# A change to a kernel

A Trainium2 kernel in raw Bass. Each change is traced through the code before it is run; then its result is given, and at the end why.

## The inputs

From the reference program:

~~~python
D_MODEL = 1024
BATCH = 1
SEQ = 1024
DEPTH = 1
DEC_BATCH = 8
DEC_SEQ = 8
PAST_LEN = 1024
PAGE_SIZE = 128
D_CONV = D_MODEL // 2
CONV_WIDTH = 3
N_HEADS = 8
HEAD_DIM = 64
D_ATT = N_HEADS * HEAD_DIM
D_FF = 4 * D_MODEL
Q_BLOCK = 128
RMS_EPS = 1e-6
SB_BIAS_INIT = -8.0
SPLIT_POINTS = (D_CONV, 2 * D_CONV, 3 * D_CONV,
                3 * D_CONV + D_ATT, 3 * D_CONV + 2 * D_ATT, 3 * D_CONV + 3 * D_ATT,
                3 * D_CONV + 3 * D_ATT + D_MODEL)
D_IN = 3 * D_CONV + 3 * D_ATT + 2 * D_MODEL
kernel_name = "hybrid_shortconv_stickbreaking_step"
_drawn_inputs = setup_inputs
def setup_inputs(seed: int = 0) -> dict:
    key = jax.random.key(seed)
    ks = jax.random.split(key, 20)
    n_pages = PAST_LEN // PAGE_SIZE
    n_used = DEC_BATCH * n_pages
    n_pool = n_used + n_used // 4
    f32 = jnp.float32
    x_prompt = jax.random.normal(ks[0], (BATCH, SEQ, D_MODEL), f32)
    x_sample = jax.random.normal(ks[1], (DEC_BATCH, DEC_SEQ, D_MODEL), f32)
    cache_k = jax.random.normal(ks[2], (DEPTH, n_pool, PAGE_SIZE, N_HEADS, HEAD_DIM), f32)
    cache_v = jax.random.normal(ks[3], (DEPTH, n_pool, PAGE_SIZE, N_HEADS, HEAD_DIM), f32)
    state_conv = jax.random.normal(ks[4], (DEPTH, DEC_BATCH, CONV_WIDTH - 1, D_CONV), f32)
    page_table = jax.random.permutation(ks[5], n_pool)[:n_used].astype(jnp.int32).reshape(DEC_BATCH, n_pages)
    norm1_w = 1.0 + 0.02 * jax.random.normal(ks[6], (DEPTH, D_MODEL), f32)
    w_in = jax.random.normal(ks[7], (DEPTH, D_MODEL, D_IN), f32) * D_MODEL ** -0.5
    conv_w = jax.random.normal(ks[8], (DEPTH, CONV_WIDTH, D_CONV), f32) * CONV_WIDTH ** -0.5
    w_proj_conv = jax.random.normal(ks[9], (DEPTH, D_CONV, D_MODEL), f32) * D_CONV ** -0.5
    w_proj_attn = jax.random.normal(ks[10], (DEPTH, D_ATT, D_MODEL), f32) * D_ATT ** -0.5
    att_bias = SB_BIAS_INIT + 0.1 * jax.random.normal(ks[16], (DEPTH, N_HEADS), f32)
    w_out = jax.random.normal(ks[11], (DEPTH, D_MODEL, D_MODEL), f32) * D_MODEL ** -0.5
    norm2_w = 1.0 + 0.02 * jax.random.normal(ks[12], (DEPTH, D_MODEL), f32)
    w_up = jax.random.normal(ks[13], (DEPTH, D_MODEL, D_FF), f32) * D_MODEL ** -0.5
    w_down = jax.random.normal(ks[14], (DEPTH, D_FF, D_MODEL), f32) * D_FF ** -0.5
    norm_f_w = 1.0 + 0.02 * jax.random.normal(ks[15], (D_MODEL,), f32)
    return {"x_prompt": x_prompt, "x_sample": x_sample, "cache_k": cache_k, "cache_v": cache_v,
            "state_conv": state_conv, "page_table": page_table, "norm1_w": norm1_w, "w_in": w_in,
            "conv_w": conv_w, "w_proj_conv": w_proj_conv, "w_proj_attn": w_proj_attn,
            "att_bias": att_bias, "w_out": w_out,
            "norm2_w": norm2_w, "w_up": w_up, "w_down": w_down, "norm_f_w": norm_f_w}
def setup_inputs(seed=0):
    import zlib
    import numpy as np
    out = dict(_drawn_inputs(seed))
    spreads = {}
    factors = {'cache_k': 5.94,
     'cache_v': 4.694,
     'w_proj_attn': 4.687,
     'att_bias': 8.0,
     'norm2_w': 3.39,
     'norm_f_w': 2.846}
    for name, (base, spread) in spreads.items():
        noise = np.random.default_rng([zlib.crc32(name.encode()), seed]).standard_normal(out[name].shape)
        drawn = base * np.exp(spread * noise) if base else spread * noise
        out[name] = __import__('jax').numpy.asarray(drawn.astype(out[name].dtype))
    for name, factor in factors.items():
        out[name] = (out[name] * factor).astype(out[name].dtype)
    return out
~~~

## The kernel

This version passes the check below. Parts that the changes do not touch are left out, as marked.

~~~python
from contextlib import ExitStack
import concourse.bass as bass
from concourse import mybir
F32 = mybir.dt.float32
F32R = mybir.dt.float32r
I32 = mybir.dt.int32
ALU = mybir.AluOpType
ACT = mybir.ActivationFunctionType
P = 128
EPS = 1e-6
Z_MAX = 40.0
MASKED = -1e30
Q, K, V, C, U, B = range(6)
GRAN = 4
N_CONST = 23
N_STEPS = 79
CONV_STEPS = 7
def ds(start, size):
    return bass.ds(start, size)
def hybrid_layer(nc, x_prompt, x_sample, cache_k, cache_v, state_conv, page_table, norm1_w, w_in, conv_w,
                 w_proj_conv, w_proj_attn, att_bias, w_out, norm2_w, w_up, w_down, norm_f_w,
                 y_prompt, y_sample, k_prompt, v_prompt, conv_prompt, k_sample, v_sample, conv_sample):
    _, SEQ, D = x_prompt.shape
    NSEQ, NEW, _ = x_sample.shape
    _, N_POOL, PAGE, NH, HD = cache_k.shape
    N_PAGES = page_table.shape[1]
    DC = state_conv.shape[3]
    D_FF = w_up.shape[2]
    SMP = NSEQ * NEW
    NTOK = SEQ + SMP
    KT = D // P
    NB = SEQ // P
    NPAIR = NH * HD // P
    PAST = N_PAGES * PAGE
    KEYS = PAST + SMP
    NQ = D_FF // D
    NITER = NSEQ // 2
    assert PAGE == P and 2 * HD == P and DC == NPAIR * P and NB == 8 and PAST == 8 * P and 2 * NEW * NSEQ == P
    CH = [(0, 364), (364, 728), (728, NTOK)]
    COL = {Q: 3 * DC, K: 3 * DC + D // 2, V: 3 * DC + D, C: DC, U: 2 * DC, B: 0}
    COL_GC, COL_GA = 3 * DC + 3 * NH * HD, 3 * DC + 3 * NH * HD + D
# ... lines 42 to 52 left out
    def rows(w):
        return w.rearrange("o (k p) n -> p (o k) n", p=P)
    win, wpc, wpa, wo, wup, wdn = map(rows, (w_in, w_proj_conv, w_proj_attn, w_out, w_up, w_down))
    ctx = ExitStack()
    with ctx:
        cursor = [(nc.sbuf_base + 31) // 32 * 32]
        def place(name, shape, dt, at=None):
            size = 4
            for n in shape[1:]:
                size *= n
            off = cursor[0] if at is None else at
            if at is None:
                cursor[0] += (size + 31) // 32 * 32
            return nc.alloc_sbuf_tensor_at(name, shape, dt, offset=off)
# ... lines 67 to 74 left out
        cw = place("cw", [P, NPAIR * 3], F32)
# ... lines 76 to 81 left out
        WIDE = KT * NTOK
# ... lines 83 to 89 left out
        br = place("br", [P, WIDE], F32)
# ... lines 91 to 96 left out
        CW = 364
# ... lines 98 to 100 left out
        CWB = -(-4 * CW // 32) * 32
        XIN = r4 + 4 * NTOK + CWB
# ... lines 103 to 107 left out
        NY = 3
# ... lines 109 to 119 left out
        NV = 2 + SEQ + NSEQ * (2 + NEW)
        vcu = place("vcu", [P, NV], F32)
        NZ, NT = 4, 4
# ... lines 123 to 130 left out
        ROWS = NPAIR * 2 * NEW
        NWIN = 2 * NPAIR
        WIN = P + 2 * NEW
# ... lines 134 to 145 left out
        def f32(t):
            return t.bitcast(F32)
        def blocks(t, n=P):
            return t.rearrange("p (k n) -> p k n", n=n)
        ps = ctx.enter_context(nc.psum_tensor("ps", [P, 8 * 512], F32))
        def bank(b, a=0, e=512):
            return ps[:, b * 512 + a:b * 512 + e]
        ZB, TURN, AVB = 3, 5, 7
        credits = []
        def sem(name, credit=0):
            s = ctx.enter_context(nc.semaphore(name))
            if credit:
                credits.append((s, credit))
            return s
# ... lines 160 to 173 left out
        dense_free = sem("dense_free", 3)
# ... lines 175 to 186 left out
        state_in = sem("state_in")
        pad_made, conv_step = sem("pad_made"), sem("conv_step")
# ... lines 189 to 209 left out
        step_done = sem("step_done")
        step_free = sem("step_free", 6)
        y_hi, y_lo, sq_made, ssq_made = (sem(n) for n in ("y_hi", "y_lo", "sq_made", "ssq_made"))
        rms_sum, rms_root, rms_made = sem("rms_sum"), sem("rms_root"), sem("rms_made")
        s_made, h_hi, h_lo = (sem(n) for n in ("s_made", "h_hi", "h_lo"))
        wf_in = sem("wf_in")
        f_turned, f_squared, f_mean, f_root, f_rec, y_made = (sem(n) for n in ("f_turned", "f_squared", "f_mean", "f_root", "f_rec", "y_made"))
        y_out = [sem(f"y_out{s}") for s in range(NY)]
        UNITS = 2 * NB
        def width(u):
            return (u % NB + 1) * P
        def groups(u):
            n = width(u) // P
            return [(a, min(a + GRAN, n)) for a in range(0, n, GRAN)]
        order = []
        dense = iter([(k, c) for k in range(6) for c in range(3)])
        def dense_step():
            order.append(("dense", *next(dense)))
        def unit_slot(n):
            def has(u):
                return 0 <= u < UNITS
            if has(n + 1):
                order.append(("logits", n + 1))
            if has(n):
                order.append(("softplus", n))
            if has(n - 1):
                order.append(("suffix", n - 1))
            if has(n - 4):
                order.append(("out", n - 4))
            if has(n - 3):
                order.extend(("low", n - 3, j) for j in range(len(groups(n - 3))))
            if has(n + 1):
                order.append(("cap", n + 1))
            if has(n - 1):
                order.append(("weights", n - 1))
            if has(n - 2):
                order.extend(("turn", n - 2, j) for j in range(len(groups(n - 2))))
            dense_half(n)
            if has(n - 3):
                order.extend(("av", n - 3, j) for j in range(len(groups(n - 3))))
        FIRST, LAST = -1, UNITS + 3
        N_LATE = 8
        late = []
        def work(n):
            return 2 * P + sum(width(u) for u in (n + 1, n - 1, n - 2, n - 3) if 0 <= u < UNITS)
        total = sum(work(n) for n in range(FIRST, LAST + 1))
        def dense_half(n):
            seen = sum(work(m) for m in range(FIRST, n + 1))
            while len(late) < 2 * N_LATE and seen * 2 * N_LATE >= (len(late) + 1) * total * 0.9:
                half = len(late) % 2
                chunk = next(dense) if half == 0 else late[-1][1:]
                late.append((("first_half", "second_half")[half], *chunk))
                order.append(late[-1])
        for _ in range(7):
            dense_step()
        order.append(("k_out", 0))
        unit_slot(-1)
        dense_step()
        order += [("k_out", 1), ("k_out", 2)]
        unit_slot(0)
        dense_step()
        dense_step()
        order += [("v_out", j) for j in range(3)]
# ... lines 273 to 275 left out
        TURNS = [e for e in order if e[0] in ("k_out", "v_out", "turn")]
        turn_no = {e: n for n, e in enumerate(TURNS)}
        N_TURN = len(TURNS)
        W_TURNS = [e for e in order if e[0] == "turn"]
        w_no = {e: n for n, e in enumerate(W_TURNS)}
        N_W = len(W_TURNS)
        assert N_TURN % 2 == 0 and N_W % NT == 0 and UNITS % NZ == 0
        N_DENSE = 18
        P1_DENSE = NPAIR * N_DENSE
        S_TURNS = 4 * GRAN + 3 + 2
        K_TURNS = 4 * GRAN
        def key_use(j):
            return 0 if isinstance(j, int) and j == 0 else j * 2 - 1
        def value_use(j, last):
            return 2 * NITER - 1 if last else j * 2 + 2
        def newest_keys(j, last):
            return j if last else j + 1
        def out_use(j):
            return 0 if isinstance(j, int) and j == 0 else j - 1
        def turns_before(j):
            return 0 if isinstance(j, int) and j == 0 else S_TURNS - K_TURNS
        def s_weights_turned(j, last):
            return j * S_TURNS + (K_TURNS if last else 2 * K_TURNS)
        def apart(eng):
            eng.sem_inc(passed, 1)
        def p1a_done(eng):
            eng.wait_ge(o_made, NPAIR * NB + 1)
            eng.wait_ge(dense_free, P1_DENSE + 3)
            eng.wait_ge(turned_used, NPAIR * N_W + NT)
            for s in range(2):
                eng.wait_ge(stage_out[s], 48 * NPAIR + 1)
            eng.wait_ge(cu_out, 16 * (1 + NSEQ) * NPAIR + 1)
        block = ctx.enter_context(nc.Block())
        @block.sync
        def _(sp_):
            def weight_tile(t, slot, views, wait):
                sp_.wait_ge(w_split, wait)
                apart(sp_)
                dst = blocks(raw[slot])
                for half, view in enumerate(views):
                    sp_.dma_start(dst[:, half * 4:half * 4 + 4, :], view).then_inc(raw_in[slot], 16)
            def halves(w, k0, col):
                return [w[:, k0 + 4 * s:k0 + 4 * s + 4, ds(col, P)] for s in range(2)]
            def row_block(it, s, b, view, n):
                sp_.wait_ge(x_turned, b + 1)
                apart(sp_)
                sp_.dma_start(xr[s][0:n, :], view).then_inc(x_in[s], 16)
# ... lines 323 to 326 left out
            def store_rows(i, tile, j):
                s = (3 * (tile == V) + j) % 2
                sp_.wait_ge(stage_made, i * 6 + 3 * (tile == V) + j + 1)
                apart(sp_)
                prompt, sample = kv_out[tile]
                if j < 2:
                    sp_.dma_start(prompt[:, j * GRAN:(j + 1) * GRAN, ds(i * P, P)], blocks(stage[s])).then_inc(stage_out[s], 16)
                else:
                    sp_.dma_start(sample[:, ds(i * P, P)], stage[s][0:SMP, 0:P]).then_inc(stage_out[s], 16)
# ... lines 336 to 364 left out
            def page_groups(j, src, use):
                for g in range(4):
                    sp_.wait_ge(page_used, use * 4 + g + 1)
                    apart(sp_)
                    numbers = [sp_.value_load(pages[0:1, ds(j * (2 * N_PAGES) + g * GRAN + n, 1)]) for n in range(GRAN)]
                    for n, page in enumerate(numbers):
                        sp_.dma_start(cache[g][:, n * NPAIR * P:(n + 1) * NPAIR * P].rearrange("p (o n) -> p o n", o=1),
                                      src[ds(page, 1), :, :].rearrange("o p n -> p o n")).then_inc(page_in[g], 16)
# ... lines 373 to 423 left out
            def step(ins):
                steps[0] += 1
                ins.then_inc(const_step, 1)
                pool.wait_ge(const_step, steps[0])
# ... lines 428 to 451 left out
            def split(t2, s, used):
                pool.wait_ge(raw_in[s], t2 * 32 + 32)
                if used is not None:
                    pool.wait_ge(*used)
                apart(pool)
                g.tensor_copy(wh[s][:, :], raw[s][:, :]).then_inc(w_hi, 1)
                return s
            def split_lo(s, t):
                pool.wait_ge(w_hi, t + 1)
                apart(pool)
                g.tensor_tensor(wl[s][:, :], raw[s][:, :], f32(wh[s][:, :]), ALU.subtract).then_inc(w_split, 1)
# ... lines 463 to 473 left out
            def p2_tile(j, n, used):
                split(j * 3 + (T0 + n // 2), n % 2, used)
                split_lo(n % 2, j * 6 + (2 * T0 + n))
            def p2_rest(j):
                p2_tile(j, 2, (gate_done, j * 12 + 3))
                p2_tile(j, 3, (gate_done, j * 12 + 6))
                p2_tile(j, 4, (proj_done, j * 6 + 3))
                p2_tile(j, 5, (gate_done, j * 12 + 9))
# ... lines 482 to 496 left out
        def _(pe):
            mm, tr = nc.tensor.matmul, nc.tensor.transpose
            def product(out, w, lo_w, ks, mov_h, mov_l, cols, first=True, last=True):
                n = len(ks)
                for a, k in enumerate(ks):
                    x = slice(k * NTOK + cols[0], k * NTOK + cols[1])
                    for m, (lhs, rhs) in enumerate(((w, mov_h), (w, mov_l), (lo_w, mov_h))):
                        ins = mm(out, lhs[:, k * P:(k + 1) * P], rhs[:, x], start=(first and a == 0 and m == 0),
                                 stop=(last and a == n - 1 and m == 2))
                return ins
            def width_of(c):
                return CH[c][1] - CH[c][0]
            def turn_rows(s, b, n):
                pe.wait_ge(x_scaled, b + 1)
                pe.wait_ge(xl_done, b + 1)
                for f in range(KT):
                    ins = tr(ps[:, s * 1024 + f * P:s * 1024 + f * P + n], xr[s][0:n, f * P:(f + 1) * P], ident[0:n, 0:n])
                ins.then_inc(x_turned, 1)
# ... lines 515 to 522 left out
            def p1a(i):
                def turn_bank(e):
                    n = turn_no[e]
                    last = TURNS[n - 2]
                    if n < 2 or last[0] == "turn":
                        pe.wait_ge(tl_made, i * N_W + (n if n < 2 else w_no[last] + 1 + 1) + 1)
                    else:
                        pe.wait_ge(stage_made, i * 6 + 3 * (last[0] == "v_out") + last[1] + 1)
                    return TURN + n % 2
                for e in order:
                    if e[0] == "dense":
                        _, k, c = e
                        d = 3 * k + c
                        pe.wait_ge(w_split, i * 6 + k + 1 + 2)
                        pe.wait_ge(dense_free, i * N_DENSE + d + 1)
                        product(bank(c, 0, width_of(c)), wh[k % 2], wl[k % 2], range(KT), xh, xl, CH[c]).then_inc(dense_done, 1)
                    elif e[0] == "first_half":
                        _, k, c = e
                        pe.wait_ge(w_split, i * 6 + k + 1 + 2)
                        pe.wait_ge(dense_free, i * N_DENSE + 3 * k + c + 1)
                        product(bank(c, 0, width_of(c)), wh[k % 2], wl[k % 2], range(KT // 2), xh, xl, CH[c], last=False)
                    elif e[0] == "second_half":
# ... lines 545 to 547 left out
                    elif e[0] == "k_out":
                        tb = turn_bank(e) * 512
                        pe.wait_ge(dense_free, i * N_DENSE + 3 * K + 3 + 3)
                        for b in range(GRAN * e[1], min(GRAN * e[1] + GRAN, NB + 1)):
                            n = P if b < NB else SMP
# ... lines 553 to 556 left out
                    elif e[0] == "v_out":
                        tb = turn_bank(e) * 512
                        pe.wait_ge(dense_free, i * N_DENSE + 3 * V + 3 + 3)
                        apart(pe)
                        for b in range(GRAN * e[1], min(GRAN * e[1] + GRAN, NB + 1)):
                            n = P if b < NB else SMP
                            ins = tr(ps[0:n, tb + (b % GRAN) * P:tb + (b % GRAN) * P + P], vcu[:, b * P:b * P + n], ident[:, :])
                        ins.then_inc(turn_full, 1)
                    elif e[0] == "logits":
                        u = e[1]
                        h, t = u // NB, u % NB
                        r = slice(h * HD, h * HD + HD)
                        pe.wait_ge(zc_ready, i * UNITS + u + 1)
                        if u == 0:
                            pe.wait_ge(dense_free, i * N_DENSE + 3 * K + 3 + 3)
                        for a in range(0, width(u), 512):
                            z = min(width(u), a + 512)
                            for m, (x, y) in enumerate(((qh, kh), (qh, kl), (ql, kh))):
                                ins = mm(ps[:, ZB * 512 + a:ZB * 512 + z], x[r, t * P:(t + 1) * P], y[r, a:z],
                                         start=(m == 0), stop=(m == 2))
                        ins.then_inc(z_full, 1)
                    elif e[0] == "turn":
                        u, (a, z) = e[1], groups(e[1])[e[2]]
                        tb = turn_bank(e)
                        if e[2] == 0:
                            pe.wait_ge(w_made, i * UNITS + u + 1)
                        for j in range(a, z):
                            ins = tr(bank(tb, (j - a) * P, (j - a + 1) * P), zc[u % NZ][:, j * P:(j + 1) * P], ident[:, :])
                        ins.then_inc(turn_full, 1)
                    elif e[0] == "av":
                        u, (a, z) = e[1], groups(e[1])[e[2]]
                        h, t = u // NB, u % NB
                        key = ("turn", u, e[2])
                        s = w_no[key] % NT
                        if e[2] == 0 and t % 2 == 0:
                            pe.wait_ge(o_made, i * NB + u // 2 + 1)
                        pe.wait_ge(tl_made, i * N_W + w_no[key] + 1 + 2)
                        if u == 0:
                            pe.wait_ge(v_made, i * 3 + 3)
                        out = bank(AVB, (t % 2) * P, (t % 2) * P + P)
                        for j in range(a, z):
                            v = vhl[:, (j * 2 + h) * P:(j * 2 + h + 1) * P]
                            mm(out, v, th[s][:, (j - a) * P:(j - a + 1) * P], start=(j == 0), stop=False)
                            ins = mm(out, v, tl[s][:, (j - a) * P:(j - a + 1) * P], start=False, stop=(j == t))
# ... lines 601 to 627 left out
            def logits(j, g):
                n, half = g // 2, g % 2
                pe.wait_ge(kct_made, j * 16 + (g + 1) * GRAN + 2)
                if g == 0:
                    pe.wait_ge(s_zc, j + 1)
                    pe.wait_ge(qblk_made, j * 4 + 4)
                for p in range(NPAIR):
                    w = n * NPAIR + p
                    ins = mm(bank(ZB + half), qblk[:, w * P:(w + 1) * P], kct[g % 2][:, p * 512:(p + 1) * 512],
                             start=(w == 0), stop=(w == NWIN - 1))
                ins.then_inc(page_used, 1)
# ... lines 639 to 700 left out
            def plain_tile(slot, tile_no, first_step, mov_h, mov_l, ready=None):
                pe.wait_ge(w_split, tile_no)
                for c in range(3):
                    pe.wait_ge(step_free, first_step + c + 1)
                    if ready is not None:
                        pe.wait_ge(ready[0], ready[1] + c)
                    product(bank(3 * slot + c, 0, width_of(c)), wh[slot], wl[slot], range(KT), mov_h, mov_l, CH[c]).then_inc(step_done, 1)
# ... lines 708 to 747 left out
        def _(act):
            A = nc.scalar.activation
# ... lines 750 to 760 left out
            def root(s, b, n):
                act.wait_ge(x_mean, b + 1)
                A(stat[s][0:n, 2:3], stat[s][0:n, 1:2], ACT.Sqrt).then_inc(x_root, 1)
            def x_hi(s, b, n, cols):
                act.wait_ge(x_turned, b + 1 + 2)
                apart(act)
                A(blocks(xh, NTOK)[:, :, cols], blocks(ps[:, s * 1024:(s + 1) * 1024])[:, :, 0:n], ACT.Copy).then_inc(xh_done, 1)
            with act.Fori(0, NB // 2) as it:
                for s in range(2):
# ... lines 770 to 784 left out
            def evac(i, d):
                k, (a, z) = d // 3, CH[d % 3]
                if k == Q:
                    z = min(z, SEQ)
                if k in (Q, K):
                    act.wait_ge(dense_done, i * N_DENSE + d + 1)
                    A((qh, kh)[k][:, a:z], bank(d % 3, 0, z - a), ACT.Copy, scale=HD ** -0.5 if k == Q else 1.0).then_inc(evac_hi, 1)
            def p1a(i):
                for e in order:
                    if e[0] in ("dense", "first_half"):
                        if 3 * e[1] + e[2] > 0:
                            evac(i, 3 * e[1] + e[2] - 1)
                    elif e[0] in ("k_out", "v_out"):
                        m = 3 * (e[0] == "v_out") + e[1]
                        s = m % 2
                        act.wait_ge(turn_full, i * N_TURN + turn_no[e] + 1)
                        act.wait_ge(stage_out[s], i * 48 + 16 * (m // 2) + 1)
                        if m >= 5:
                            act.wait_ge(v_made, i * 3 + m - 4)
                        n, w = (P, 512) if e[1] < 2 else (SMP, P)
                        tb = (TURN + turn_no[e] % 2) * 512
                        A(stage[s][0:n, 0:w], ps[0:n, tb:tb + w], ACT.Copy).then_inc(stage_made, 1)
                    elif e[0] == "softplus":
                        u = e[1]
                        act.wait_ge(zc_ready, i * UNITS + u + 1 + 1)
                        A(sp[u % 2][:, 0:width(u)], zc[u % NZ][:, 0:width(u)], ACT.Exp).then_inc(exp_done, 1)
                        act.wait_ge(exp_done, i * UNITS + u + 1)
                        A(sp[u % 2][:, 0:width(u)], sp[u % 2][:, 0:width(u)], ACT.Ln, bias=1.0).then_inc(sp_made, 1)
                    elif e[0] == "weights":
                        u = e[1]
                        act.wait_ge(arg_made, i * UNITS + u + 1)
                        A(zc[u % NZ][:, 0:width(u)], zc[u % NZ][:, 0:width(u)], ACT.Exp).then_inc(w_made, 1)
                    elif e[0] == "turn":
                        u, (a, z) = e[1], groups(e[1])[e[2]]
                        act.wait_ge(turn_full, i * N_TURN + turn_no[e] + 1)
                        act.wait_ge(turned_used, i * N_W + w_no[e] + 1)
                        A(th[w_no[e] % NT][:, 0:(z - a) * P], bank(TURN + turn_no[e] % 2, 0, (z - a) * P), ACT.Copy).then_inc(th_made, 1)
                    elif e[0] == "out":
                        u = e[1]
                        h, t = u // NB, u % NB
                        if t % 2 == 1:
                            act.wait_ge(turned_used, i * N_W + w_no[("turn", u, len(groups(u)) - 1)] + 1 + NT)
                            act.wait_ge(o_made, i * NB + u // 2 + 1)
                            r, o = slice(h * HD, h * HD + HD), slice(HD - h * HD, 2 * HD - h * HD)
                            A(otmp[r, :], ps[o, AVB * 512:AVB * 512 + 2 * P], ACT.Copy).then_inc(otmp_made, 1)
            act.preload_act_table_set("natural_log_exp_and_others")
            with act.Fori(0, NPAIR) as i:
                p1a(i)
            def keys(j, between=()):
                for t in range(4 * GRAN):
                    for at, f in between:
                        if at == t:
                            f(j - 1)
                    g, a = t // GRAN, t % GRAN
                    if a == 0:
                        act.wait_ge(page_used, key_use(j) * 4 + (g - 1 if g >= 2 else 0) + 4)
                    act.wait_ge(s_turned, j * S_TURNS - turns_before(j) + t + 1)
                    A(blocks(kct[g % 2][:, :], 512)[:, :, a * P:(a + 1) * P], blocks(bank(TURN + t % 2)), ACT.Copy).then_inc(kct_made, 1)
            def softplus(j):
                act.wait_ge(s_zc, j + 1 + 1)
                A(sp_s[:, :], zs_c[:, :], ACT.Exp).then_inc(s_exp, 1)
                act.wait_ge(s_exp, j + 1)
                A(sp_s[:, :], sp_s[:, :], ACT.Ln, bias=1.0).then_inc(s_sp, 1)
            def weights(j):
                act.wait_ge(s_arg, j + 1)
                A(zs_c[:, :], zs_c[:, :], ACT.Exp).then_inc(s_w, 1)
            def values(j, last):
                for t in range(3):
                    n = P if t < 2 else SMP
                    w = 512 if t < 2 else P
                    act.wait_ge(s_turned, s_weights_turned(j, last) + t + 1)
                    A(swT[0:n, t * 512:t * 512 + w], ps[0:n, (TURN + t % 2) * 512:(TURN + t % 2) * 512 + w], ACT.Copy).then_inc(swt_made, 1)
                for n in range(2):
                    act.wait_ge(so_full, j * 2 + n + 1)
                    A(so[n][:, :], ps[0:ROWS, n * 512:(n + 1) * 512], ACT.Copy).then_inc(so_copied, 1)
            p1a_done(act)
            keys(0)
# ... lines 862 to 868 left out
            for k in range(KT):
                A(bh[:, k * NTOK:(k + 1) * NTOK], br[:, k * NTOK:(k + 1) * NTOK], ACT.Copy).then_inc(b_hi, 1)
            with act.Fori(0, KT // 2) as j:
                for h in range(2):
# ... lines 873 to 916 left out
            for b in range(NB + 1):
# ... lines 918 to 921 left out
                if b >= 2:
                    act.wait_ge(y_made, b - 1)
                A(sqf[0:n, :], ps[0:n, (b % 4) * 1024:(b % 4) * 1024 + D], ACT.Square, accum_out=stat[s][0:n, 0:1]).then_inc(f_squared, 1)
                act.wait_ge(f_mean, b + 1)
                A(stat[s][0:n, 2:3], stat[s][0:n, 1:2], ACT.Sqrt).then_inc(f_root, 1)
        @block.vector
        def _(v):
            V_ = nc.vector
# ... lines 930 to 932 left out
            def scale_rows(s, b, n, first):
                r = stat[s]
                v.wait_ge(x_squared, b + 1)
                V_.tensor_scalar(r[0:n, 1:2], r[0:n, 0:1], 1.0 / D, EPS, ALU.mult, ALU.add).then_inc(x_mean, 1)
            def normalise(s, b, n):
                r = stat[s]
                v.wait_ge(x_root, b + 1)
                V_.reciprocal(r[0:n, 3:4], r[0:n, 2:3]).then_inc(x_rec, 1)
                v.wait_ge(x_rec, b + 1)
                V_.scalar_tensor_tensor(out=xr[s][0:n, :], in0=xr[s][0:n, :], scalar=r[0:n, 3:4], in1=w1b[0:n, :],
                                        op0=ALU.mult, op1=ALU.mult).then_inc(x_scaled, 1)
            def x_lo(s, b, n, cols):
                v.wait_ge(xh_done, b + 1)
                V_.tensor_tensor(blocks(xl, NTOK)[:, :, cols], blocks(ps[:, s * 1024:(s + 1) * 1024])[:, :, 0:n],
                                 f32(blocks(xh, NTOK)[:, :, cols]), ALU.subtract).then_inc(xl_done, 1)
# ... lines 948 to 957 left out
            SB = 2 + SEQ
            def evac(i, d):
                k, c = d // 3, d % 3
                a, z = CH[c]
                src = bank(c, 0, z - a)
                v.wait_ge(dense_done, i * N_DENSE + d + 1)
                at = i * NTOK
                if k == Q:
                    e = min(z, SEQ)
                    v.wait_ge(evac_hi, i * 6 + d + 1)
                    if c == 2:
                        V_.tensor_scalar(qs[:, ds(i * SMP, SMP)], bank(c, e - a, z - a), HD ** -0.5, None, ALU.mult).then_inc(qs_made, 1)
                    V_.scalar_tensor_tensor(out=ql[:, a:e], in0=bank(c, 0, e - a), scalar=HD ** -0.5, in1=f32(qh[:, a:e]),
                                            op0=ALU.mult, op1=ALU.subtract).then_inc(dense_free, 1)
                elif k == K:
                    v.wait_ge(evac_hi, i * 6 + d + 1)
                    if c == 2:
                        V_.tensor_copy(ks[:, ds(i * SMP, SMP)], bank(c, SEQ - a, z - a)).then_inc(ks_made, 1)
                    V_.tensor_tensor(kl[:, a:z], src, f32(kh[:, a:z]), ALU.subtract).then_inc(dense_free, 1)
                elif k == V:
                    if c == 0:
                        v.wait_ge(cu_out, i * (16 * (1 + NSEQ)) + 1)
                    V_.tensor_copy(vcu[:, a:z], src).then_inc(dense_free, 1)
                elif k == C:
                    V_.tensor_copy(br[:, ds(at + a, z - a)], src).then_inc(dense_free, 1)
                elif k == U:
                    if c == 0:
                        v.wait_ge(turn_full, i * N_TURN + turn_no[("v_out", 2)] + 1)
                        V_.memset(vcu[:, 0:2], 0.0).then_inc(pad_made, 1)
                    e = min(z, SEQ)
                    v.wait_ge(dense_free, i * N_DENSE + 3 * C + 3 + 3)
                    ins = V_.tensor_tensor(vcu[:, 2 + a:2 + e], ps[:, c * 512:c * 512 + e - a], br[:, ds(at + a, e - a)], ALU.mult)
                    if c == 2:
                        ins.then_inc(conv_step, 1)
                        x = c * 512 + e - a
                        ins = V_.tensor_tensor(vcu[:, SB:NV].rearrange("p (b x) -> p b x", x=2 + NEW)[:, :, 2:2 + NEW],
                                               ps[:, x:x + SMP].rearrange("p (b t) -> p b t", t=NEW),
                                               br[:, ds(at + SEQ, SMP)].rearrange("p (b t) -> p b t", t=NEW), ALU.mult)
                    ins.then_inc(dense_free, 1)
                    if c == 2:
                        v.wait_ge(dense_free, i * N_DENSE + d + 1 + 3)
                        v.wait_ge(state_in, i * (16 * NSEQ) + 16 * NSEQ)
                        v.wait_ge(pad_made, i + 1)
                        v.wait_ge(conv_step, i * CONV_STEPS + 1)
                        wc = [cw[:, ds(i * 3 + w, 1)] for w in range(3)]
                        outs = (br[:, ds(at, SEQ)], br[:, ds(at + SEQ, SMP)].rearrange("p (b t) -> p b t", t=NEW))
                        ins_ = [(vcu[:, w:w + SEQ], vcu[:, SB:NV].rearrange("p (b x) -> p b x", x=2 + NEW)[:, :, w:w + NEW]) for w in range(3)]
                        for w in range(3):
                            for q in range(2):
                                if w == 0:
                                    op = V_.tensor_scalar(outs[q], ins_[w][q], wc[w], None, ALU.mult)
                                else:
                                    v.wait_ge(conv_step, i * CONV_STEPS + 1 + 2 * (w - 1) + q + 1)
                                    op = V_.scalar_tensor_tensor(out=outs[q], in0=ins_[w][q], scalar=wc[w], in1=outs[q], op0=ALU.mult, op1=ALU.add)
                                op.then_inc(conv_step, 1)
                elif k == B:
                    if c == 0:
                        v.wait_ge(conv_step, i * CONV_STEPS + CONV_STEPS)
                    V_.tensor_tensor(br[:, ds(at + a, z - a)], src, br[:, ds(at + a, z - a)], ALU.mult).then_inc(dense_free, 1)
            def p1a(i):
                for e in order:
                    if e[0] in ("dense", "first_half"):
                        if 3 * e[1] + e[2] > 0:
                            evac(i, 3 * e[1] + e[2] - 1)
                    elif e[0] == "cap":
                        u = e[1]
                        W, h = width(u), u // NB
                        v.wait_ge(z_full, i * UNITS + u + 1)
                        bias = bias_p[:, ds(i * 2 + h, 1)]
                        if W > P:
                            V_.tensor_scalar(zc[u % NZ][:, 0:W - P], ps[:, ZB * 512:ZB * 512 + W - P], bias, Z_MAX, ALU.add, ALU.min)
                        V_.scalar_tensor_tensor(out=zc[u % NZ][:, W - P:W], in0=ps[:, ZB * 512 + W - P:ZB * 512 + W], scalar=bias,
                                                in1=diag_cap[:, :], op0=ALU.add, op1=ALU.min).then_inc(zc_ready, 1)
                    elif e[0] == "suffix":
                        u = e[1]
                        W = width(u)
                        rev = sp[u % 2][:, 0:W][:, ::-1]
                        v.wait_ge(sp_made, i * UNITS + u + 1)
                        V_.tensor_tensor_scan(rev, rev, rev, 0.0, ALU.add, ALU.bypass).then_inc(suffix_made, 1)
                        v.wait_ge(suffix_made, i * UNITS + u + 1)
                        V_.tensor_tensor(zc[u % NZ][:, 0:W], zc[u % NZ][:, 0:W], sp[u % 2][:, 0:W], ALU.subtract).then_inc(arg_made, 1)
                    elif e[0] == "low":
                        e = ("turn", *e[1:])
                        (a, z), s = groups(e[1])[e[2]], w_no[e] % NT
                        w = (z - a) * P
                        v.wait_ge(th_made, i * N_W + w_no[e] + 1)
                        V_.tensor_tensor(tl[s][:, 0:w], bank(TURN + turn_no[e] % 2, 0, w), f32(th[s][:, 0:w]), ALU.subtract).then_inc(tl_made, 1)
                    elif e[0] == "v_out":
                        m = 3 + e[1]
                        s = m % 2
                        v.wait_ge(stage_made, i * 6 + m + 1)
                        if e[1] < 2:
                            src = stage[s][:, :].rearrange("p (b h d) -> p b h d", h=2, d=HD)
                            dst = vhl[:, e[1] * GRAN * 2 * P:(e[1] + 1) * GRAN * 2 * P].rearrange("p (b h x d) -> p b h x d", h=2, x=2, d=HD)
                            for h in range(2):
                                V_.tensor_copy(dst[:, :, h, h, :], src[:, :, h, :]).then_inc(vh_made, 1)
                            v.wait_ge(vh_made, i * 4 + 2 * e[1] + 2)
                            V_.tensor_tensor(dst[:, :, 0, 1, :], src[:, :, 0, :], f32(dst[:, :, 0, 0, :]), ALU.subtract)
                            V_.tensor_tensor(dst[:, :, 1, 0, :], src[:, :, 1, :], f32(dst[:, :, 1, 1, :]), ALU.subtract).then_inc(v_made, 1)
                        else:
                            V_.tensor_copy(vs[:, ds(i * P, P)], stage[s][0:SMP, 0:P]).then_inc(v_made, 1)
                    elif e[0] == "out":
                        u = e[1]
                        h, t = u // NB, u % NB
                        if t % 2 == 1:
                            r = slice(h * HD, h * HD + HD)
                            v.wait_ge(otmp_made, i * NB + u // 2 + 1)
                            V_.tensor_tensor(br[r, ds(i * NTOK + (4 * NTOK + (t - 1) * P), 2 * P)], ps[r, AVB * 512:AVB * 512 + 2 * P],
                                             otmp[r, :], ALU.add).then_inc(o_made, 1)
                evac(i, N_DENSE - 1)
            with v.Fori(0, NPAIR) as i:
                p1a(i)
            def own_q(j):
                for n in range(2):
                    for h in range(2):
                        r = slice(h * HD, h * HD + HD)
                        dst = qblk[r, n * NPAIR * WIN:(n + 1) * NPAIR * WIN].rearrange("p (w x) -> p w x", x=WIN)[:, :, h * NEW:h * NEW + NEW]
                        src = qs[r, :].rearrange("p (w x) -> p w x", x=SMP)[:, :, ds(j * (2 * NEW) + n * NEW, NEW)]
                        V_.tensor_copy(dst, src).then_inc(qblk_made, 1)
            def capped(j):
                v.wait_ge(new_z_full, j + 1)
                V_.scalar_tensor_tensor(out=zs_c[:, PAST:KEYS], in0=bank(AVB, 0, SMP), scalar=bias_s[:, 0:1],
                                        in1=new_cap[:, ds(j * SMP, SMP)], op0=ALU.add, op1=ALU.min).then_inc(new_z_read, 1)
                V_.tensor_scalar(zs_c[:, 0:PAST], ps[:, ZB * 512:ZB * 512 + PAST], bias_s[:, 0:1], Z_MAX,
                                 ALU.add, ALU.min).then_inc(s_zc, 1)
            def suffix(j):
                rev = sp_s[:, :][:, ::-1]
                v.wait_ge(s_sp, j + 1)
                V_.tensor_tensor_scan(rev, rev, rev, 0.0, ALU.add, ALU.bypass).then_inc(s_suffix, 1)
                v.wait_ge(s_suffix, j + 1)
                V_.tensor_tensor(zs_c[:, :], zs_c[:, :], sp_s[:, :], ALU.subtract).then_inc(s_arg, 1)
            def values(j, last):
                for n in range(2):
                    v.wait_ge(s_turned, s_weights_turned(j, last) + 3 + n + 1)
                    for h in range(2):
                        r = slice(h * HD, h * HD + HD)
                        step_ = ROWS + 2 * NEW
                        src = ps[r, (TURN + 1 - n) * 512:(TURN + 1 - n) * 512 + NPAIR * step_].rearrange("p (w x) -> p w x", x=step_)[:, :, h * NEW:h * NEW + NEW]
                        dst = blocks(br[r, :], NTOK)[:, NPAIR:2 * NPAIR, ds(j * (2 * NEW) + (SEQ + n * NEW), NEW)]
                        ins = V_.tensor_copy(dst, src)
                    ins.then_inc(so_made, 1)
# ... lines 1099 to 1111 left out
            for k in range(KT):
                x = slice(k * NTOK, (k + 1) * NTOK)
                v.wait_ge(b_hi, k + 1)
                V_.tensor_tensor(bl[:, x], br[:, x], f32(bh[:, x]), ALU.subtract).then_inc(b_lo, 1)
            v.wait_ge(b_lo, KT)
            with v.Fori(0, KT // 2) as j:
                for h in range(2):
                    for c in range(3):
# ... lines 1120 to 1123 left out
                        v.wait_ge(gate_free, j * 12 + 6 * h + c + 3 + 1 + 2)
                        V_.tensor_tensor(m, bank(2 + 2 * (d % 2), 0, w), sgc[:, a:z], ALU.mult).then_inc(gated_c, 1)
                        V_.tensor_tensor(sga[:, a:z], bank(3 + 2 * (d % 2), 0, w), sga[:, a:z], ALU.mult).then_inc(gated_a, 1)
                        v.wait_ge(gated_c, j * 6 + d + 1)
                        v.wait_ge(gated_a, j * 6 + d + 1)
                        V_.tensor_tensor(m, m, sga[:, a:z], ALU.add).then_inc(m_made, 1)
            for c in range(3):
                a, z = CH[c]
# ... lines 1132 to 1159 left out
                    def low(n):
                        a, z = CH[n % 3]
                        y = ds((j * 2 + n // 3) * NTOK + a, z - a)
                        v.wait_ge(h_hi, g * (3 * KT) + j * 6 + n + 1)
                        V_.tensor_tensor(hl[:, y], ts_[n % 2][:, 0:z - a], f32(hh[:, y]), ALU.subtract).then_inc(h_lo, 1)
# ... lines 1165 to 1190 left out
INPUTS = ["x_prompt", "x_sample", "cache_k", "cache_v", "state_conv", "page_table", "norm1_w", "w_in", "conv_w",
          "w_proj_conv", "w_proj_attn", "att_bias", "w_out", "norm2_w", "w_up", "w_down", "norm_f_w"]
def kernel(**inputs):
# ... lines 1194 to 1204 left out
    for name in INPUTS:
        a = np.ascontiguousarray(inputs[name])
        arrays["in_" + name] = a
        args.append(nc.dram_tensor("in_" + name, a.shape, mybir.dt.from_np(a.dtype), kind="ExternalInput").ap())
    for name, shape in shapes:
        args.append(nc.dram_tensor("out_" + name, shape, F32, kind="ExternalOutput").ap())
# ... lines 1211 to 1214 left out
~~~

## The check

Each version is built for the chip and then run in the instruction-level simulator with its race detector on. The run must end, and the outputs must be finite and agree with the reference within bounds. A version can fail by a data race, a semaphore race, a deadlock, NaN or inf, wrong values, a read of memory that it has not written, or a refusal by the build. The simulator fills memory that was never written with NaN and refuses most reads of bytes that still belong to an earlier tile.

## Change 1, to the kernel above

~~~diff
--- before.py
+++ after.py
@@ -216,8 +216,9 @@
         f_turned, f_squared, f_mean, f_root, f_rec, y_made = (sem(n) for n in ("f_turned", "f_squared", "f_mean", "f_root", "f_rec", "y_made"))
         y_out = [sem(f"y_out{s}") for s in range(NY)]
         UNITS = 2 * NB
+        UNIT = [(h, t) for top in range(NB - 1, 0, -2) for h in range(2) for t in (top, top - 1)]
         def width(u):
-            return (u % NB + 1) * P
+            return (UNIT[u][1] + 1) * P
         def groups(u):
             n = width(u) // P
             return [(a, min(a + GRAN, n)) for a in range(0, n, GRAN)]
@@ -234,32 +235,39 @@
                 order.append(("softplus", n))
             if has(n - 1):
                 order.append(("suffix", n - 1))
-            if has(n - 4):
-                order.append(("out", n - 4))
             if has(n - 3):
                 order.extend(("low", n - 3, j) for j in range(len(groups(n - 3))))
             if has(n + 1):
                 order.append(("cap", n + 1))
             if has(n - 1):
                 order.append(("weights", n - 1))
+            if taps:
+                order.append(taps.pop(0))
+            dense_half(n)
             if has(n - 2):
                 order.extend(("turn", n - 2, j) for j in range(len(groups(n - 2))))
-            dense_half(n)
+            if has(n - 4):
+                order.append(("out", n - 4))
             if has(n - 3):
                 order.extend(("av", n - 3, j) for j in range(len(groups(n - 3))))
         FIRST, LAST = -1, UNITS + 3
         N_LATE = 8
-        late = []
+        late, taps = [], []
         def work(n):
             return 2 * P + sum(width(u) for u in (n + 1, n - 1, n - 2, n - 3) if 0 <= u < UNITS)
         total = sum(work(n) for n in range(FIRST, LAST + 1))
         def dense_half(n):
             seen = sum(work(m) for m in range(FIRST, n + 1))
-            while len(late) < 2 * N_LATE and seen * 2 * N_LATE >= (len(late) + 1) * total * 0.9:
+            while len(late) < 2 * N_LATE and seen * 2 * N_LATE >= (len(late) + 1) * total * 1.0:
                 half = len(late) % 2
                 chunk = next(dense) if half == 0 else late[-1][1:]
                 late.append((("first_half", "second_half")[half], *chunk))
+                if late[-1] == ("first_half", B, 1):
+                    order.extend(taps)
+                    taps.clear()
                 order.append(late[-1])
+                if late[-1] == ("first_half", B, 0):
+                    taps.extend(("conv", w) for w in range(3))
         for _ in range(7):
             dense_step()
         order.append(("k_out", 0))
@@ -564,7 +572,7 @@
                         ins.then_inc(turn_full, 1)
                     elif e[0] == "logits":
                         u = e[1]
-                        h, t = u // NB, u % NB
+                        h, t = UNIT[u]
                         r = slice(h * HD, h * HD + HD)
                         pe.wait_ge(zc_ready, i * UNITS + u + 1)
                         if u == 0:
@@ -585,10 +593,10 @@
                         ins.then_inc(turn_full, 1)
                     elif e[0] == "av":
                         u, (a, z) = e[1], groups(e[1])[e[2]]
-                        h, t = u // NB, u % NB
+                        h, t = UNIT[u]
                         key = ("turn", u, e[2])
                         s = w_no[key] % NT
-                        if e[2] == 0 and t % 2 == 0:
+                        if e[2] == 0 and u % 2 == 0:
                             pe.wait_ge(o_made, i * NB + u // 2 + 1)
                         pe.wait_ge(tl_made, i * N_W + w_no[key] + 1 + 2)
                         if u == 0:
@@ -821,8 +829,8 @@
                         A(th[w_no[e] % NT][:, 0:(z - a) * P], bank(TURN + turn_no[e] % 2, 0, (z - a) * P), ACT.Copy).then_inc(th_made, 1)
                     elif e[0] == "out":
                         u = e[1]
-                        h, t = u // NB, u % NB
-                        if t % 2 == 1:
+                        h, t = UNIT[u]
+                        if u % 2 == 1:
                             act.wait_ge(turned_used, i * N_W + w_no[("turn", u, len(groups(u)) - 1)] + 1 + NT)
                             act.wait_ge(o_made, i * NB + u // 2 + 1)
                             r, o = slice(h * HD, h * HD + HD), slice(HD - h * HD, 2 * HD - h * HD)
@@ -994,34 +1002,36 @@
                                                ps[:, x:x + SMP].rearrange("p (b t) -> p b t", t=NEW),
                                                br[:, ds(at + SEQ, SMP)].rearrange("p (b t) -> p b t", t=NEW), ALU.mult)
                     ins.then_inc(dense_free, 1)
-                    if c == 2:
-                        v.wait_ge(dense_free, i * N_DENSE + d + 1 + 3)
-                        v.wait_ge(state_in, i * (16 * NSEQ) + 16 * NSEQ)
-                        v.wait_ge(pad_made, i + 1)
-                        v.wait_ge(conv_step, i * CONV_STEPS + 1)
-                        wc = [cw[:, ds(i * 3 + w, 1)] for w in range(3)]
-                        outs = (br[:, ds(at, SEQ)], br[:, ds(at + SEQ, SMP)].rearrange("p (b t) -> p b t", t=NEW))
-                        ins_ = [(vcu[:, w:w + SEQ], vcu[:, SB:NV].rearrange("p (b x) -> p b x", x=2 + NEW)[:, :, w:w + NEW]) for w in range(3)]
-                        for w in range(3):
-                            for q in range(2):
-                                if w == 0:
-                                    op = V_.tensor_scalar(outs[q], ins_[w][q], wc[w], None, ALU.mult)
-                                else:
-                                    v.wait_ge(conv_step, i * CONV_STEPS + 1 + 2 * (w - 1) + q + 1)
-                                    op = V_.scalar_tensor_tensor(out=outs[q], in0=ins_[w][q], scalar=wc[w], in1=outs[q], op0=ALU.mult, op1=ALU.add)
-                                op.then_inc(conv_step, 1)
                 elif k == B:
                     if c == 0:
                         v.wait_ge(conv_step, i * CONV_STEPS + CONV_STEPS)
                     V_.tensor_tensor(br[:, ds(at + a, z - a)], src, br[:, ds(at + a, z - a)], ALU.mult).then_inc(dense_free, 1)
+            def conv(i, w):
+                if w == 0:
+                    v.wait_ge(dense_free, i * N_DENSE + 3 * U + 3 + 3)
+                    v.wait_ge(state_in, i * (16 * NSEQ) + 16 * NSEQ)
+                    v.wait_ge(pad_made, i + 1)
+                    v.wait_ge(conv_step, i * CONV_STEPS + 1)
+                wc = cw[:, ds(i * 3 + w, 1)]
+                outs = (br[:, ds(i * NTOK, SEQ)], br[:, ds(i * NTOK + SEQ, SMP)].rearrange("p (b t) -> p b t", t=NEW))
+                ins_ = (vcu[:, w:w + SEQ], vcu[:, SB:NV].rearrange("p (b x) -> p b x", x=2 + NEW)[:, :, w:w + NEW])
+                for q in range(2):
+                    if w == 0:
+                        op = V_.tensor_scalar(outs[q], ins_[q], wc, None, ALU.mult)
+                    else:
+                        v.wait_ge(conv_step, i * CONV_STEPS + 1 + 2 * (w - 1) + q + 1)
+                        op = V_.scalar_tensor_tensor(out=outs[q], in0=ins_[q], scalar=wc, in1=outs[q], op0=ALU.mult, op1=ALU.add)
+                    op.then_inc(conv_step, 1)
             def p1a(i):
                 for e in order:
                     if e[0] in ("dense", "first_half"):
                         if 3 * e[1] + e[2] > 0:
                             evac(i, 3 * e[1] + e[2] - 1)
+                    elif e[0] == "conv":
+                        conv(i, e[1])
                     elif e[0] == "cap":
                         u = e[1]
-                        W, h = width(u), u // NB
+                        W, h = width(u), UNIT[u][0]
                         v.wait_ge(z_full, i * UNITS + u + 1)
                         bias = bias_p[:, ds(i * 2 + h, 1)]
                         if W > P:
@@ -1058,11 +1068,11 @@
                             V_.tensor_copy(vs[:, ds(i * P, P)], stage[s][0:SMP, 0:P]).then_inc(v_made, 1)
                     elif e[0] == "out":
                         u = e[1]
-                        h, t = u // NB, u % NB
-                        if t % 2 == 1:
+                        h, t = UNIT[u]
+                        if u % 2 == 1:
                             r = slice(h * HD, h * HD + HD)
                             v.wait_ge(otmp_made, i * NB + u // 2 + 1)
-                            V_.tensor_tensor(br[r, ds(i * NTOK + (4 * NTOK + (t - 1) * P), 2 * P)], ps[r, AVB * 512:AVB * 512 + 2 * P],
+                            V_.tensor_tensor(br[r, ds(i * NTOK + (4 * NTOK + t // 2 * (2 * P)), 2 * P)], ps[r, AVB * 512:AVB * 512 + 2 * P],
                                              otmp[r, :], ALU.add).then_inc(o_made, 1)
                 evac(i, N_DENSE - 1)
             with v.Fori(0, NPAIR) as i:
~~~

### Trace

1. Hunks in order:
   - `UNIT` reorders the 16 units as (0,7),(0,6),(1,7),(1,6),(0,5)… and `width` follows it.
   - `unit_slot`: `out` moves behind `turn`, `dense_half` moves ahead of `turn`, and a tap is popped ahead of `dense_half`.
   - `dense_half`: the factor goes from 0.9 to 1.0, and `("conv", w)` events are queued after the first half of B0 and flushed before that of B1.
   - PE `logits` and `av`: `UNIT[u]`, with the `o_made` wait on u even. ACT `out`: u odd.
   - DVE: the conv block leaves `evac` for `conv(i, w)`, `cap` takes h from `UNIT`, and `out` writes `br` at `t // 2 * (2 * P)`.

2. Counts. Widths in blocks are 8,7,8,7,6,5,6,5,4,3,4,3,2,1,2,1, 72 in all. Groups are 2 for units 0..7 and 1 after, so `N_W` = 24, `N_TURN` = 30 and `UNITS` = 16. All three printed asserts hold. W = 1024 fills exactly banks 3 and 4 from `ZB`.

3. Can a late chunk come too early? `total` = 21·256 + 4·9216 = 42240. After n=-1, seen = 256+1024 = 1280, times 16 is 20480. After n=0 seen is 2432, times 16 is 38912. Both are below 42240, so no late half is taken from `dense` before V2 and C0 are issued. At n=1 seen is 4736 (75776): one half, the first half of C1. Closed by 38912 < 42240.

4. Do all 16 halves appear? At n=19 seen equals `total`, and `seen * 16 >= 16 * total * 1.0` is an exact equality, hence true, provided slot 19 runs. The loop over the later slots is left out (273 to 275). `out` of unit 15 already needed n=19 in the earlier code, so the slot range does not depend on the change.

5. Where do the taps fall? Late counts are n=2: 2, n=3: 4, n=4: 5, n=5: 7, n=6: 8, n=7: 9, n=8: 10, n=9: 11. Half number 11 is the first half of chunk 15 = B0, in slot 9. Slot 10 pops conv 0, then has the second half of B0. Slot 11 pops conv 1, then the first half of B1 becomes due, and `order.extend(taps)` puts conv 2 before it. DVE runs `evac` of U2 at the first half of B0, before conv 0. It runs `evac` of B0 at the first half of B1, after conv 2, with `conv_step >= 7i+7`. Counts: U2 gives 1 and six taps give 7. Closed.

6. Conv waits. The old `d + 1 + 3` with d=14 is 18, and the new `3 * U + 3 + 3` is 18. `state_in`, `pad_made` and `conv_step >= 7i+1` moved along. Tap 1 q=0 waits for 7i+2, meaning tap 0 q=0 is complete, and q=1 waits for 7i+3. Tap 2 q=1 waits for 7i+5. This is needed, since DRAIN alone does not protect a same-engine read-after-write (the Trainium skill, "VectorE: DVE Perf Modes"). Does anything between taps overwrite `vcu` or the C slice of `br`? The interleaved `out` writes start at 4·NTOK plus i·NTOK, a different range. B0 waits for 7. V of the next trip writes `vcu` after that wait. The DMA that fills the state columns is left out, and its completion wait is kept.

7. First unit now has t=7. `logits(0)` waits `dense_free >= 18i+3K+6`, so all K and Q chunks are evacuated, and its 1024 keys exist. On DVE and ACT the K2 evacuation sits at the V0 event, ahead of slot -1, so there is no cycle. `av(0)` needs all eight V blocks and waits `v_made >= 3i+3`. ACT's use of `m - 4` shows no credit there, so this means all three V pieces. Closed.

8. Z banks and zc slots. `logits(u)` waits for `cap(u-1)`. `cap(u)` in slot u-1 overwrites `zc[u%4]`, last read by `turn(u-4)` in slot u-2. `low(u-4)` precedes `cap(u)` on DVE, and its `th_made` wait follows `turn_full`. Suffix(u-2) also precedes `cap(u)`, which frees `sp[u%2]` before `softplus(u)`.

9. Turn banks. Turn (0,0) is number 6, its predecessor is v_out 1. (0,1) follows v_out 2. Turn (1,0) waits for low of (0,0), in slot 3 ahead of it. At the change of group count, (8,0) waits low (7,0), (9,0) waits low (7,1), and (10,0) waits low (8,0), all issued in time. For `th`, w=4 (unit 2, slot 4) needs av of w=0 (slot 3). w=16 needs w=12, unit 6, long before. Last turns 28 and 29 against the next trip's 0 and 1: `tl_made` at 24(i+1)+1 and +2 with two credits means lows 22 and 23 are complete.

10. AV bank. Pair 0 is t=7 at columns 128..255, then t=6 at 0..127. The second group's start clears bits across the whole bank (the Trainium skill, "PSUM — Partial Sum Buffer"), but unit 0's sum is complete and its data stay. `av(2)` in slot 5 waits `o_made >= 8i+2`, given by `out(1)` in slot 5. Is there a cycle? ACT reaches `out(1)` after `turn(3)`, and PE issues `turn(3)` before `av(2)`. That turn needs `low(2)`, earlier on DVE in slot 5, and w_made(3) from slot 4. ACT `out(1)` needs `turned_used` of av(1), slot 4. DVE adds only after `otmp_made`, so ACT and DVE do not meet in bank 7. No cycle.

11. Output place. For u=1, t=6: 6//2·256 = 768, covering blocks 6 and 7, matching columns 0..127 and 128..255. For u=15, t=0 gives 0, h=1. Both units of each pair share h, so `r`, `o` and the bias agree.

12. Dense halves ahead of `turn` on PE: the first half of d waits for `evac(d-3)`, an earlier DVE event. DVE's `evac(d-1)` waits for a second half already issued. At slot 19 `evac(17)` follows the loop. The weight split schedule on Pool is partly left out, but dense order and semaphore totals are unchanged. PE and ACT printed branches skip `conv` events.

13. Weighing: no fault found. The riskiest new access is the write of `av(2)` into bank 7 right behind the later `out(1)`. It is closed by `pe.wait_ge(o_made, i * NB + u // 2 + 1)` under `u % 2 == 0`. Next is B0's read of `br`, closed by the `CONV_STEPS` wait. The forecast is that it passes, with residual risk in the left-out lines.

Verdict before the run: it passes the check (chance of passing: 91 in 100).

### Result

The version passed the check.

## Why change 1 passed

A near version deadlocked:

~~~text
DeadlockException: Deadlock detected!
simulate(): machine quiescent with 7 timeline(s) still parked — deadlock:
  Core 0: DVE waits for an instruction of its own.
  The program has branches, so an instruction said to be still to come may never run.
  Core 0: DVE is stuck at I-6228 (TensorTensor, kernel.py:1004): conv_step (Sem144) is 5 and must be >= 7. DVE I-6142 (TensorTensor, kernel.py:993) adds 1 on each pass of its loop, and DVE is stuck in that loop at I-6228; 6 more instructions would add to it.
[cut]
~~~

From that version to this one (the hunks that bear on the fault; 6 others are left out):

~~~diff
--- before.py
+++ after.py
@@ -241,4 +242,6 @@
             if has(n - 1):
                 order.append(("weights", n - 1))
+            if taps:
+                order.append(taps.pop(0))
             dense_half(n)
             if has(n - 2):
@@ -256,13 +259,14 @@
         def dense_half(n):
             seen = sum(work(m) for m in range(FIRST, n + 1))
-            while len(late) < 2 * N_LATE and seen * 2 * N_LATE >= (len(late) + 1) * total * 0.9:
+            while len(late) < 2 * N_LATE and seen * 2 * N_LATE >= (len(late) + 1) * total * 1.0:
                 half = len(late) % 2
                 chunk = next(dense) if half == 0 else late[-1][1:]
                 late.append((("first_half", "second_half")[half], *chunk))
+                if late[-1] == ("first_half", B, 1):
+                    order.extend(taps)
+                    taps.clear()
                 order.append(late[-1])
-            at = len(late) - 2 * (3 * B - 10) - 1
-            if at >= 0 and len(taps) < 3:
-                order.append(("conv", len(taps)))
-                taps.append(n)
+                if late[-1] == ("first_half", B, 0):
+                    taps.extend(("conv", w) for w in range(3))
         for _ in range(7):
             dense_step()
~~~

The fragile place is where the convolution taps stand relative to B on the vector engine's in-order queue. `evac` of B0 waits, ahead of its multiply, at `v.wait_ge(conv_step, i * CONV_STEPS + CONV_STEPS)` and runs at the event `("first_half", B, 1)`. All three `conv` events must therefore come earlier in `order`. The code guarantees this: on reaching `("first_half", B, 1)`, `order.extend(taps)` runs before `order.append(late[-1])`. Here conv 0 goes into slot 10 and conv 1 into slot 11, and conv 2 is flushed in slot 11 just ahead of B1. U2 gives 1 and six tap instructions give 6, which makes 7.

The near version appended each half first and a tap after it, from the 11th half on. Conv 0 followed the first half of B0, conv 1 its second half, and conv 2 the first half of B1. At that event the count was 1 + 2 + 2 = 5. The message says the same: "conv_step (Sem144) is 5 and must be >= 7", with DVE waiting for its own later instruction. The rule comes from the code and the message: an in-order queue cannot pass a wait that only its later instructions meet.

The unit reorder also holds: both units of a pair share h, and `t // 2 * (2 * P)` matches the AV columns.

The trace in hindsight. The forecast was right. Step 5 decided it: it placed conv 2 before the first half of B1 and counted 7, exactly where the near version stood at 5. Its slot counts (2, 4, 5, 7, 8, 9, 10, 11) recompute correctly.

Step 9 is false in "unit 6, long before": `av(6)` is in slot 9 and the turn of unit 8 in slot 10, one slot apart. The order still holds through `turned_used`, which with its four credits needs 13 `av` groups, w 0 to 12.

Step 4 rested on the left-out slot loop, step 6 on the left-out DMA into the state columns, and step 12 on the partly left-out weight split. The pass settles these for the simulator only; the chip is not run.

To carry over. When work is moved out of a chunk's evacuation into separate events of an in-order queue, place every event against the one that waits for their total, and count the semaphore at that wait.
